# A change to a kernel

A Trainium2 kernel in raw Bass. Each change is traced through the code before it is run; then its result is given, and at the end why.

## The inputs

From the reference program:

~~~python
D_MODEL = 1024
BATCH = 1
SEQ = 256
DEPTH = 4
CHUNK = 64
N_MIXERS = 3
A_HEADS = 16
A_HEAD_DIM = D_MODEL // A_HEADS
A_LEFT_CHUNKS = 8
A_BAND = (A_LEFT_CHUNKS + 1) * CHUNK
A_REL_CLIP = 128
B_HEADS = 4
B_KEY_DIM = D_MODEL // 2
B_VAL_DIM = D_MODEL
B_HK = B_KEY_DIM // B_HEADS
B_HV = B_VAL_DIM // B_HEADS
B_GATE_RANK = 16
B_GATE_TAU = 16.0
C_HEADS = 8
C_HEAD_DIM = D_MODEL // (2 * C_HEADS)
C_Q_BLOCK = 128
T5_BUCKETS = 32
T5_MAX_DIST = 128
FFN_HIDDEN = ((8 * D_MODEL + 3 * 256 - 1) // (3 * 256)) * 256
DN_ALPHA = (2.0 * DEPTH) ** 0.25
DN_BETA = (8.0 * DEPTH) ** -0.25
N_A = (DEPTH + 2) // 3
N_B = (DEPTH + 1) // 3
N_C = DEPTH // 3
LN_EPS = 1e-5
RMS_EPS = 1e-6
DEPTH_2 = 1
N_MEM = 256
A_HEADS_2 = 8
A_HEAD_DIM_2 = 64
A_WIDTH = A_HEADS_2 * A_HEAD_DIM_2
IDX_HEADS = 8
IDX_DIM = 64
TOPK_MAX = 256
Q_BLOCK = 128
CONV_WIDTH = 512
CONV_K = 3
X_HEADS = 4
X_HEAD_DIM = D_MODEL // X_HEADS
D_FF = 2816
ROPE_THETA = 10000.0
EPS = 1e-6
_drawn_inputs = setup_inputs
def setup_inputs(seed=0):
    out = dict(first_inputs(seed))
    for name, value in second_inputs(seed + 1).items():
        if name != "x":
            out[name + "_2"] = value
    return out
def setup_inputs(seed=0):
    import zlib
    import numpy as np
    out = dict(_drawn_inputs(seed))
    spreads = {}
    factors = {'a_rel_bias': 4.552,
     'b_b_g': 3.72,
     'b_g_norm': 6.476,
     'c_lam_q2': 3.849,
     'c_lam_k2': 2.903,
     'c_g_norm': 7.308,
     'ffn2_pre_g_2': 2.928,
     'ffn2_post_g_2': 4.27}
    for name, (base, spread) in spreads.items():
        noise = np.random.default_rng([zlib.crc32(name.encode()), seed]).standard_normal(out[name].shape)
        drawn = base * np.exp(spread * noise) if base else spread * noise
        out[name] = __import__('jax').numpy.asarray(drawn.astype(out[name].dtype))
    for name, factor in factors.items():
        out[name] = (out[name] * factor).astype(out[name].dtype)
    return out
~~~

## The kernel

This version passes the check below. Parts that the changes do not touch are left out, as marked.

~~~python
import math
from contextlib import ExitStack
import numpy as np
import concourse.bass as bass
from concourse import mybir
F32 = mybir.dt.float32
F32R = mybir.dt.float32r
ALU = mybir.AluOpType
ACT = mybir.ActivationFunctionType
AX = mybir.AxisListType
P = 128
D = 1024
S = 256
NB = S // P
KD = D // P
CH = 64
FF = 2816
DEPTH = 4
ALPHA = (2.0 * DEPTH) ** 0.25
LN_EPS = 1e-5
RMS_EPS = 1e-6
MASKED = -1e30
TAKEN = -3e38
TOPK = 64
A_CLIP = 128
A_TAB = 2 * A_CLIP + 1
A_H = 16
C_H = 8
T5_N = 32
REL = 2 * S
UNIT = 2048
RAW_SLOTS = 3
SPLIT_SLOTS = 4
class Engine:
    def __init__(self, sem, name):
        self.sem, self.name, self.count, self.seen, self.program = sem, name, 0, {}, []
    def wait(self, after):
        for sem, value in after:
            key = sem.name
            if self.seen.get(key, 0) < value:
                self.seen[key] = value
                self.program.append((None, sem, value))
    def do(self, make, after=()):
        self.wait(after)
        self.count += 1
        self.program.append((make, self.sem, 1))
        return (self.sem, self.count)
    def quiet(self, make, after=()):
        self.wait(after)
        self.program.append((make, None, 0))
    def dma(self, sem, value, out, in_, after=()):
        self.wait(after)
        self.program.append((lambda e: e.dma_start(out, in_), sem, 16))
        return (sem, value)
    def emit(self, e):
        for make, sem, n in self.program:
            if make is None:
                e.wait_ge(sem, n)
            elif sem is None:
                make(e)
            else:
                make(e).then_inc(sem, n)
def build_program(nc, ins, out, stop=None):
    with ExitStack() as ctx:
        def semaphore(name):
            return ctx.enter_context(nc.semaphore(name))
        def sbuf(name, shape, dt=F32, scope=None):
            return (scope or ctx).enter_context(nc.sbuf_tensor(name, shape, dt))
        pe = Engine(semaphore("pe_done"), "pe")
        act = Engine(semaphore("act_done"), "act")
        dve = Engine(semaphore("dve_done"), "dve")
        pool = Engine(semaphore("pool_done"), "pool")
        sp = Engine(semaphore("sp_unused"), "sp")
# ... lines 74 to 84 left out
        bank = [ctx.enter_context(nc.psum_tensor(f"bank{i}", [P, 1024], F32)) for i in range(4)]
        def half(i):
            return bank[i // 2][:, 512 * (i % 2):512 * (i % 2) + 512]
        bank_free = [[] for _ in range(8)]
        one_shot = [0]
        def load(engine, name, out_ap, in_ap, after=()):
            one_shot[0] += 1
            return engine.dma(semaphore(f"dma_{name}"), 16, out_ap, in_ap, after)
        raw_sem = [semaphore(f"w_raw_full{i}") for i in range(RAW_SLOTS)]
        units = []
        def unit_F(w, row0, rows, c0, cols):
            src = w[row0:row0 + rows, c0:c0 + cols].rearrange("(t p) c -> p t c", p=P)
            units.append((src, rows // P, cols))
# ... lines 98 to 102 left out
        def issue_load():
            n = st.loaded
            src, tiles, cols = units[n]
            dst = raw[n % RAW_SLOTS][:, 0:tiles * cols].rearrange("p (t c) -> p t c", c=cols)
            sp.dma(raw_sem[n % RAW_SLOTS], 16 * (n // RAW_SLOTS + 1), dst, src,
                   st.split_done.get(n - RAW_SLOTS, ()))
            st.loaded += 1
        def issue_split():
            n = st.split
            _, tiles, cols = units[n]
            size = tiles * cols
            r, h, l = raw[n % RAW_SLOTS][:, 0:size], w_hi[n % SPLIT_SLOTS][:, 0:size], w_lo[n % SPLIT_SLOTS][:, 0:size]
            arrived = (raw_sem[n % RAW_SLOTS], 16 * (n // RAW_SLOTS + 1))
            free = [st.freed[n - SPLIT_SLOTS]] if n >= SPLIT_SLOTS else []
            hi = act.do(lambda e: e.activation(h, r, ACT.Copy), [arrived, *free])
            lo = dve.do(lambda e: e.tensor_tensor(l, r, h.bitcast(F32), ALU.subtract), [arrived, hi, *free])
            st.split_done[n] = [hi, lo]
            st.split += 1
            if st.loaded < len(units):
                issue_load()
        def pump(limit=SPLIT_SLOTS):
            while limit and st.split < len(units) and st.split < st.used + SPLIT_SLOTS:
                issue_split()
                limit -= 1
        def take(tiles, cols):
            n = st.used
            assert units[n][1:] == (tiles, cols), (n, units[n], tiles, cols)
            while st.split <= n:
                issue_split()
            parts = [x[n % SPLIT_SLOTS][:, 0:tiles * cols].rearrange("p (t c) -> p t c", c=cols) for x in (w_hi, w_lo)]
            st.used += 1
            return n, parts, st.split_done[n]
        PASSES = ((0, 0), (0, 1), (1, 0))
        def halves_F(aT, k0, tiles, cols, psum, ready, evacuate, pumps=2):
            held = []
            def step(m):
                if m == 0:
                    held.extend(take(tiles, cols))
                n, w, split = held
                after = [*split, *ready()]
                for t in range(tiles):
                    for i, (wi, ai) in enumerate(PASSES):
                        o, lhsT, rhs = psum[:, m, :], w[wi][:, t, m * P:(m + 1) * P], aT[ai][:, k0 + t, :]
                        start, stop = t == 0 and i == 0, t == tiles - 1 and i == 2
                        make = (lambda e, o=o, lhsT=lhsT, rhs=rhs, start=start, stop=stop:
                                e.matmul(o, lhsT, rhs, start=start, stop=stop))
                        if stop and m == cols // P - 1:
                            token = pe.do(make, after)
                        else:
                            pe.quiet(make, after)
                if m == cols // P - 1:
                    st.freed[n] = token
                    evacuate(token)
                    pump(pumps)
            return [lambda m=m: step(m) for m in range(cols // P)]
        def products_F(aT, k0, tiles, count, ready, evacuate, first_bank=0):
            steps = []
            for c in range(count):
                r = first_bank + c % 4
                ps = half(r).rearrange("p (m n) -> p m n", n=S)
                def done(token, c=c, r=r, ps=ps):
                    bank_free[r] = evacuate(c, ps, token)
                steps += halves_F(aT, k0, tiles, 256, ps, lambda r=r: [*ready, *bank_free[r]], done)
            return steps
        def rows_T(b, aT, unit, k0, tiles, cols, psum, first, last, after, halves=None):
            n, w, split = unit
            for c in (range((cols + 511) // 512) if halves is None else halves):
                width = min(512, cols - 512 * c)
                for t in range(tiles):
                    for i, (ai, wi) in enumerate(PASSES):
                        o = psum[c][:, 0:width]
                        lhsT = aT[ai][:, k0 + t, b * P:(b + 1) * P]
                        rhs = w[wi][:, t, 512 * c:512 * c + width]
                        start, stop = first and t == 0 and i == 0, last and t == tiles - 1 and i == 2
                        make = (lambda e, o=o, lhsT=lhsT, rhs=rhs, start=start, stop=stop:
                                e.matmul(o, lhsT, rhs, start=start, stop=stop))
                        if t == tiles - 1 and i == 2:
                            token = pe.do(make, [*split, *after])
                        else:
                            pe.quiet(make, [*split, *after])
            return token
        def opening_T(aT, steps, psums, ready, banks_ready, second, evacuate):
            held = []
            for s, step in enumerate(steps):
                held.append(take(*step[1:]))
                token = rows_T(0, aT, held[s], *step, psums[0], s == 0, s == len(steps) - 1, [*ready, *banks_ready(0)])
                if s == len(steps) - 2:
                    ready_1 = second()
            evacuate(0, token)
            for s, step in enumerate(steps):
                token = rows_T(1, aT, held[s], *step, psums[1], s == 0, s == len(steps) - 1, [*ready_1, *banks_ready(1)])
                st.freed[held[s][0]] = token
                if s == len(steps) - 1:
                    evacuate(1, token)
                pump(1)
        released = [[]]
        def closing_T(aT, steps, ready, norm, tail=3, banks=0, started=(), between=()):
            total, between = len(steps), list(between)
            norm.banks = banks
            psums = [[half(banks + 2 * b + c) for c in range(2)] for b in range(NB)]
            def go(b, unit, s, halves=None):
                bank = [] if s else [*bank_free[banks + 2 * b], *bank_free[banks + 2 * b + 1]]
                return rows_T(b, aT, unit, *steps[s], psums[b], s == 0, s == total - 1, [*ready(s), *bank], halves)
            begun = len(started)
            for s in range(begun, total - tail):
                unit = take(*steps[s][1:])
                for b in range(NB):
                    token = go(b, unit, s)
# ... lines 211 to 216 left out
            for s in range(max(begun, total - tail), total):
                unit = take(*steps[s][1:])
                held[0].append((unit, s))
                held[1].append((unit, s))
# ... lines 221 to 229 left out
                    if c == 1 and k == len(held[1]) - 1:
                        norm.hand_on(0)
                    token = go(1, unit, s, [c])
                    if c == 1:
                        st.freed[unit[0]] = token
                if c == 1:
                    released[0] = everything_before()
                    pump(1)
                norm.gather(1, c, token)
            norm.finish(1)
            pump(3)
        def everything_before():
            return [(e.sem, e.count) for e in (pe, act, dve, pool) if e.count]
        def rsqrt_of(col, token, eps, factor, scale=1.0):
            w = col.shape[1]
            k = scale ** -2
            t = dve.do(lambda e: e.tensor_scalar(col, col, factor * k, eps * k, ALU.mult, ALU.add), [token])
            return pool.do(lambda e: e.tensor_tensor(col, col, minus_half[:, 0:w], ALU.pow), [t, half_ready])
        def sum_of_squares(col, src, scratch, after):
            return act.do(lambda e: e.activation(scratch, src, ACT.Square, accum_out=col), after)
        def split_activation(hi, lo, src, after, free):
            a = act.do(lambda e: e.activation(hi, src, ACT.Copy), [*after, *free])
            b = dve.do(lambda e: e.tensor_tensor(lo, src, hi.bitcast(F32), ALU.subtract), [*after, a, *free])
            return [a, b]
        def to_feature_major(src, block, dst, ready, free, tiles=KD, t0=0, gain=None, banks=(4, 5), defer=None):
            if defer is not None:
                return lambda: to_feature_major(src, block, dst, ready, free, tiles, t0, gain, banks)
            tokens = []
            for q in range(0, tiles, 4):
                k = min(4, tiles - q)
                bk = banks[(q // 4) % len(banks)]
                ps = half(bk)[:, 0:k * P].rearrange("p (t n) -> p t n", n=P)
                for j in range(k):
                    make = (lambda e, ps=ps, j=j, q=q: e.transpose(ps[:, j, :], src[:, (q + j) * P:(q + j + 1) * P], ident[:, :]))
                    after = [*(ready if len(ready) != tiles // 4 else ready[0:q // 4 + 1]), *bank_free[bk], ident_ready]
                    if j == k - 1:
                        t = pe.do(make, after)
                    else:
                        pe.quiet(make, after)
                hi = dst[0][:, t0 + q:t0 + q + k, block * P:(block + 1) * P]
                lo = dst[1][:, t0 + q:t0 + q + k, block * P:(block + 1) * P]
                if gain is None:
                    got = split_activation(hi, lo, ps, [t], free)
                    bank_free[bk] = got
                else:
                    g = gain[0][:, q:q + k].unsqueeze(2).to_broadcast([P, k, P])
                    turn = scratch_turn[0]
                    scratch_turn[0] = 1 - turn
                    scaled = gain_scratch[:, turn, 0:k, :]
                    s = dve.do(lambda e, ps=ps, g=g, scaled=scaled: e.tensor_tensor(scaled, ps, g, ALU.mult),
                               [t, *gain[1], *scratch_free[turn]])
                    bank_free[bk] = [s]
                    got = split_activation(hi, lo, scaled, [s], free)
                    scratch_free[turn] = got
                tokens += got
            return tokens
        gain_scratch = sbuf("gain_scratch", [P, 2, 4, P])
        scratch_free, scratch_turn = [[], []], [0]
        ident_ready = load(sp, "ident", ident[:, :], ins["c_ident"])
        x_rows = ins["x"].rearrange("o (b p) d -> p (o b) d", p=P)
        x_ready = [load(sp, f"x{b}", resid[:, b, :], x_rows[:, b, :]) for b in range(NB)]
        half_ready = pool.do(lambda e: e.memset(minus_half[:, :], -0.5))
        FT = FF // 256
        def units_cols_F(w, c0, n, rows=D):
            for c in range(n):
                unit_F(w, 0, rows, c0 + c * 256, 256)
        def units_rows_T(w, rows, c0=0, cols=D):
            tiles = UNIT // cols
            for k in range(0, rows, tiles * P):
                unit_F(w, k, min(tiles * P, rows - k), c0, cols)
        def units_qkv(w):
            units_rows_T(w, D, 2 * D, D)
            for g in range(4):
                for c0 in (0, D):
                    unit_F(w, 0, D, c0 + g * 256, 256)
        def units_ffn(wg, g0, wu, u0, wd):
            for c in range(FT):
                unit_F(wg, 0, D, g0 + c * 256, 256)
                unit_F(wu, 0, D, u0 + c * 256, 256)
            units_rows_T(wd, FF)
        def plan():
            for i in range(DEPTH):
                if i % 3 == 0:
                    units_qkv(ins["a_w_qkv"][i // 3])
                    units_rows_T(ins["a_w_o"][i // 3], D)
                elif i == 1:
                    w = ins["b_w_in"][0]
                    units_rows_T(w, D, D, D)
                    units_cols_F(w, 512, 2)
                    units_rows_T(w, D, 2 * D, D)
                    units_cols_F(w, 0, 2)
                    units_rows_T(ins["b_w_o"][0], D)
                else:
                    units_qkv(ins["c_w_qkv"][0])
                    units_rows_T(ins["c_w_o"][0], D)
                w = ins["ffn_w_gate_up"][i]
                units_ffn(w, 0, w, FF, ins["ffn_w_down"][i])
            units_ffn(ins["ffn1_w1_2"][0], 0, ins["ffn1_w3_2"][0], 0, ins["ffn1_w2_2"][0])
            w = ins["w_in_2"][0]
            units_rows_T(w, D, 0, D)
            unit_F(w, 0, D, 1024, 200)
            units_cols_F(w, 2760, 8)
            units_cols_F(w, 1736, 4)
# ... lines 333 to 345 left out
        def load_gain(which, name, row, width=D):
            dst = (gain_g, gain_b)[which][:, 0:width]
            src = bass.AP(tensor=row.tensor, offset=row.offset, ap=[[0, P], [1, width]])
            return load(sp, name, dst, src, gain_free[which])
        def vectors(name, width, parts=P):
            t = sbuf(f"cols_{name}", [parts, width])
            return t, load(act, f"cols_{name}", t[:, :], ins[name])
# ... lines 353 to 356 left out
        ext_dram = {"a0": nc.dram_tensor("ext_a0", [A_H, REL], F32, kind="Internal").ap(),
                    "a1": nc.dram_tensor("ext_a1", [A_H, REL], F32, kind="Internal").ap(),
                    "c": nc.dram_tensor("ext_c", [C_H, REL], F32, kind="Internal").ap()}
# ... lines 360 to 392 left out
        def load_bias(name, dst, key, heads, order, after):
# ... lines 394 to 401 left out
            for b in range(NB):
                c0 = b * P + P * (b + 1) - CH
                tokens.append(pool.do(lambda e, c0=c0: e.memset(dst[P - CH:P, :, c0:c0 + CH], MASKED), [*tokens, (pool.sem, pool.count)]))
            return tokens
        out_rows = out.rearrange("o (b p) d -> p (o b) d", p=P)
# ... lines 407 to 413 left out
        def acc_ready(b):
            return [*bank_free[2 * b], *bank_free[2 * b + 1]]
        def steps_T(rows, cols=D, k0=0):
            tiles = UNIT // cols
            return [(k, min(tiles, rows // P - k), cols) for k in range(k0, rows // P, tiles)]
        def both(pair):
            return [*pair[0], *pair[1]]
        make_bias_rows = bias_rows()
        class Norm:
            to_xT = True
            banks = 0
            def hand_on(self, b):
                if self.to_xT:
                    src, token = self.next_input[b]
                    xT_ready[b] = to_feature_major(src, b, xT, token, xT_free[b], gain=self.gain)
                    (resid_read if self.gain is None else work_free)[b] = list(xT_ready[b])
        class LayerNorm(Norm):
            gain = None
            def __init__(self, name, i, then=None):
                self.g = load_gain(0, f"{name}_g{i}", ins[f"{name}_g"][i])
                self.b = load_gain(1, f"{name}_b{i}", ins[f"{name}_b"][i])
                self.sums, self.next_input, self.then = [[], []], [None, None], then
                if then:
                    self.gain = pre_gain[then]
            def gather(self, b, c, done):
                sl = slice(512 * c, 512 * c + 512)
                t = dve.do(lambda e: e.scalar_tensor_tensor(work[:, b, sl], resid[:, b, sl], ALPHA, half(self.banks + 2 * b + c), op0=ALU.mult, op1=ALU.add),
                           [done, *resid_token[b], *work_free[b]])
                bank_free[self.banks + 2 * b + c] = [t]
                self.sums[b].append(dve.do(lambda e: e.bn_stats(stats[:, b, 6 * c:6 * c + 6], work[:, b, sl]), [t, *stats_free[b]]))
            def finish(self, b):
# ... lines 445 to 447 left out
                r = rsqrt_of(var, t, LN_EPS, 1.0)
                got = []
                for c in range(2):
                    sl = slice(512 * c, 512 * c + 512)
                    got.append(dve.do(lambda e, sl=sl: e.scalar_tensor_tensor(wk[:, sl], wk[:, sl], mean, gain_g[:, sl],
                                                                              op0=ALU.subtract, op1=ALU.mult), [t, self.g]))
                fin = []
                for c in range(2):
                    sl = slice(512 * c, 512 * c + 512)
                    fin.append(dve.do(lambda e, sl=sl: e.scalar_tensor_tensor(resid[:, b, sl], wk[:, sl], var, gain_b[:, sl],
                                                                              op0=ALU.mult, op1=ALU.add), [got[c], r, self.b, *resid_read[b]]))
                gain_free[0], gain_free[1] = got, fin
                work_free[b] = stats_free[b] = resid_token[b] = fin
                self.next_input[b] = (resid[:, b, :], fin)
                if self.then:
                    self.next_input[b] = (work[:, b, :], pre_norm(resid, b, fin))
        def pre_norm(src, b, ready):
            row, wk, s = src[:, b, :], work[:, b, :], stats[:, b, :]
            t = sum_of_squares(s[:, 0:1], row, wk, [*ready, *work_free[b], *stats_free[b]])
            r = rsqrt_of(s[:, 0:1], t, RMS_EPS, 1.0 / D)
            n = dve.do(lambda e: e.tensor_scalar(wk, row, s[:, 0:1], None, ALU.mult), [r, t])
            stats_free[b] = [n]
            return [n]
        class PostNorm(Norm):
            def __init__(self, name, factor, then):
                self.g = load_gain(0, name, ins[name][0])
                self.factor, self.sq, self.next_input = factor, [[], []], [None, None]
                self.to_xT = then is not None
                self.gain = pre_gain[then] if then else None
            def gather(self, b, c, done):
                sl = slice(512 * c, 512 * c + 512)
                self.sq[b].append(sum_of_squares(stats[:, b, c:c + 1], half(self.banks + 2 * b + c), work[:, b, sl], [done, *work_free[b], *stats_free[b]]))
            def finish(self, b):
                row, wk, s = resid[:, b, :], work[:, b, :], stats[:, b, :]
                t = dve.do(lambda e: e.tensor_tensor(s[:, 2:3], s[:, 0:1], s[:, 1:2], ALU.add), self.sq[b])
                r = rsqrt_of(s[:, 2:3], t, RMS_EPS, 1.0 / D, scale=self.factor)
                parts, fin = [], []
                for c in range(2):
# ... lines 486 to 496 left out
        def ffn(name, before, arena_free, norm):
# ... lines 498 to 503 left out
            def gate(r, psg, psu, tg, tu):
                a = act.do(lambda e: e.activation(sg[:, r, :], half(psg), ACT.Silu), [tg, *sg_free[r]])
                bank_free[psg] = [a]
                h = dve.do(lambda e: e.tensor_tensor(hf[:, r, :], half(psu), sg[:, r, :], ALU.mult), [tu, a, *hf_free[r]])
                bank_free[psu] = sg_free[r] = [h]
                return h
            units_0 = []
            late = []
            for b in range(NB):
# ... lines 513 to 524 left out
                h = gate(b, 2 * b, 2 * b + 1, tg, token)
                got = to_feature_major(hf[:, b, :], b, hT, [h], arena_free, tiles=4, banks=(4 + b,), defer=True)
                late.append(got)
            x_all = both(xT_ready)
            pending = []
            for c in range(2, FT):
                r = c % 2
                for k in range(2):
# ... lines 533 to 537 left out
                    def evac(token, k=k, r=r):
                        pending.append(token)
                    bk = 2 * k + r
                    for step in halves_F(xT, 0, KD, 256, half(bk).rearrange("p (m n) -> p m n", n=S),
                                         lambda bk=bk: [*x_all, *bank_free[bk]], evac):
                        step()
                tg, tu = pending
                pending = []
                h = gate(r, r, 2 + r, tg, tu)
                src = hf[:, r, :].rearrange("p (m n) -> p m n", n=S)
                got = split_activation(hT[0][:, 2 * c:2 * c + 2, :], hT[1][:, 2 * c:2 * c + 2, :], src, [h], arena_free)
                hf_free[r] = got
                h_ready[c] = got
            xT_free[0] = xT_free[1] = [tu]
            closing_T(hT, steps_T(FF), lambda s: h_ready[s], norm, banks=4)
            scope.close()
        def reversed_block(ap):
            step, n = ap.ap[-1]
            return bass.AP(tensor=ap.tensor, offset=ap.offset + step * (n - 1), ap=[*ap.ap[:-1], [-step, n]])
        def queries_backwards(ap):
            return [reversed_block(ap[:, :, b * P:(b + 1) * P]) for b in range(NB)]
        class Soft:
            def __init__(self, name, scope):
                self.p = sbuf(f"{name}_p", [P, 2, 4, S], scope=scope)
                self.s = sbuf(f"{name}_s", [P, 2, 16], scope=scope)
                self.pT = sbuf(f"{name}_pT", [P, 2, 2, 4, P], scope=scope)
                self.p_free, self.pT_free = [[], []], [[], []]
        def softmax(soft, r, slots, nk, logits):
            p, s = soft.p[:, r, 0:slots, 0:nk], soft.s[:, r, :]
            m = dve.do(lambda e: e.reduce_max(s[:, 0:slots], p, AX.X), logits)
            m = dve.do(lambda e: e.tensor_scalar(s[:, 4:4 + slots], s[:, 0:slots], -1.0, None, ALU.mult), [m])
            ex = [act.do(lambda e, i=i: e.activation(p[:, i, :], p[:, i, :], ACT.Exp, bias=s[:, 4 + i:5 + i],
                                                     accum_out=s[:, 8 + i:9 + i]), [m]) for i in range(slots)]
            return ex
        def reciprocals(soft, r, slots, ex):
            s = soft.s[:, r, :]
            return dve.do(lambda e: e.reciprocal(s[:, 12:12 + slots], s[:, 8:8 + slots]), ex)
        def normalise(soft, r, slots, nk, ex):
            rc = reciprocals(soft, r, slots, ex)
            p, s = soft.p[:, r, 0:slots, 0:nk], soft.s[:, r, :]
            return [dve.do(lambda e, i=i: e.tensor_scalar(p[:, i, :], p[:, i, :], s[:, 12 + i:13 + i], None, ALU.mult),
                           [rc, ex[i]]) for i in range(slots)]
        def transpose_p(soft, r, slots, nkb, src, ready, banks, backwards=False):
            got = []
            for kb in range(nkb):
                bk = banks[kb]
                ps = half(bk)[:, 0:slots * P].rearrange("p (i n) -> p i n", n=P)
                for i in range(slots):
                    make = lambda e, ps=ps, i=i, kb=kb: e.transpose(ps[:, i, :], src[:, i, kb * P:(kb + 1) * P], ident[:, :])
                    if i == slots - 1:
                        t = pe.do(make, [*ready, *bank_free[bk]])
                    else:
                        pe.quiet(make, [*ready, *bank_free[bk]])
                dst = soft.pT[:, r, kb, 0:slots, :]
                if backwards:
                    dst = reversed_block(dst)
                if kb == 0:
                    c = act.do(lambda e, dst=dst, ps=ps: e.activation(dst, ps, ACT.Copy), [t, *soft.pT_free[r]])
                else:
                    c = dve.do(lambda e, dst=dst, ps=ps: e.tensor_copy(dst, ps), [t, *soft.pT_free[r]])
                bank_free[bk] = [c]
                got.append(c)
            return got, t
        SLOTS = (0, 2, 1, 3)
        def interleaved(jobs, score, transpose, values, fill):
# ... lines 603 to 618 left out
        def groups_qkv(name, arena_free, before, scope, after_v):
# ... lines 620 to 623 left out
            def second():
                before.hand_on(1)
                return xT_ready[1]
            vt = []
            def evacuate(b, done):
                for c in range(2):
                    make = ((lambda e, b=b, c=c: e.activation(v[:, b, 512 * c:512 * c + 512], acc_T[b][c], ACT.Copy)) if c else
                            (lambda e, b=b, c=c: e.tensor_copy(v[:, b, 512 * c:512 * c + 512], acc_T[b][c])))
                    t = (act if c else dve).do(make, [done, *arena_free])
                    bank_free[2 * b + c] = [t]
                    vt.append(t)
            opening_T(xT, steps_T(D), acc_T, xT_ready[0], acc_ready, second, evacuate)
            after_v()
            def evac(c, ps, token):
                g, dst = c // 2, (qT, kT)[c % 2][:, (c // 2) % 2, :, :]
                free = [token, *arena_free, *(qk_free[g - 2] if g >= 2 else [])]
                if c % 2 == 0:
                    u = [act.do(lambda e, d=d, b=b: e.activation(d, ps[:, :, b * P:(b + 1) * P], ACT.Copy), free)
                         for b, d in enumerate(queries_backwards(dst))]
                else:
                    u = [act.do(lambda e: e.activation(dst, ps, ACT.Copy), free)]
                qk_ready[g] += u
                if c == 7:
                    xT_free[0] = xT_free[1] = [token]
                return u
            steps = products_F(xT, 0, KD, 8, both(xT_ready), evac)
            return qT, kT, v, vt, steps, qk_ready, qk_free
        def out_fill(aT, a_tokens, plan):
            started = []
            def step(s, b):
                if s == len(started):
                    started.append((take(2, D), [0, 1]))
                unit, left = started[s]
                bank = [] if s else acc_ready(b)
                token = rows_T(b, aT, unit, 2 * s, 2, D, acc_T[b], s == 0, False, [*both(a_tokens[s]), *bank])
                left.remove(b)
                if not left:
                    st.freed[unit[0]] = token
                    pump(2)
            return [lambda s=s, b=b: step(s, b) for s, b in plan], started
        def mixer_a(j, arena_free, before, norm):
# ... lines 665 to 667 left out
            soft = Soft(name, scope)
            aT = [sbuf(f"{name}_oT_hi", [P, KD, S], F32R, scope), sbuf(f"{name}_oT_lo", [P, KD, S], F32R, scope)]
            order = [(lambda dst, g=g, e=e: dst[:, 4 * g + 2 * e:4 * g + 2 * e + 2, :], 4 * g + e, [[2 * REL, 2]])
                     for g in range(A_H // 4) for e in range(2)]
            bias_ready = []
            if j == 0:
                def after_v():
                    make_bias_rows()
                    bias_ready.extend(load_bias(f"{name}_bias", bias, name, A_H, order, arena_free))
            else:
                bias_ready.extend(load_bias(f"{name}_bias", bias, name, A_H, order, arena_free))
                after_v = lambda: None
            qT, kT, v, vt, steps, qk_ready, qk_free = groups_qkv(name, arena_free, before, scope, after_v)
            a_tokens = [[[], []] for _ in range(4)]
            jobs = [(g, b) for g in range(A_H // 4) for b in range(NB)]
# ... lines 683 to 700 left out
                def finish():
                    ready[n] = normalise(soft, r, 4, nk, ex)
                return finish
            def transpose(n):
                g, b = jobs[n]
                ready[n], tp = transpose_p(soft, n % 2, 4, b + 1, soft.p[:, n % 2], ready[n], (6, 7), backwards=True)
                soft.p_free[n % 2] = [tp]
            def values(n):
# ... lines 709 to 719 left out
                cols = slice(b * P, (b + 1) * P)
                a_tokens[g][b] = bank_free[6] = split_activation(aT[0][:, 2 * g:2 * g + 2, cols], aT[1][:, 2 * g:2 * g + 2, cols],
                                                                 ps, [t], arena_free)
            attention_and_out(steps, score, transpose, values, aT, a_tokens, norm)
            scope.close()
        def attention_and_out(steps, score, transpose, values, aT, a_tokens, norm):
            for _ in range(5):
                steps.pop(0)()
            out_steps, started = out_fill(aT, a_tokens, [(0, 0), (0, 1), (1, 0), (1, 1), (2, 0)])
            def fill(n, place):
                for _ in range({-2: 1, -1: 2}.get(n, 1)):
                    if n < 4:
                        steps.pop(0)()
                    elif out_steps:
                        out_steps.pop(0)()
            interleaved(8, score, transpose, values, fill)
            assert not steps and not out_steps
            closing_T(aT, steps_T(D), lambda s: both(a_tokens[s]), norm, started=started)
        def mixer_b(arena_free, before, norm):
            H = 4
            NC = S // CH
# ... lines 741 to 762 left out
            gn_ready = load(sp, "b_g_norm", gn[:, :], bass.AP(tensor=row.tensor, offset=row.offset, ap=[[0, P], [1, 256]]))
            m = pool.do(lambda e: e.memset(keep[:, :], 1.0), [*arena_free, (pool.sem, pool.count)])
            keep_ready = pool.do(lambda e: e.memset(keep[:, :].rearrange("p (n c) -> p n c", c=CH)[:, :, 0:1], 0.0), [m])
            def second():
                before.hand_on(1)
                return xT_ready[1]
            vt = []
            def evacuate(b, done):
                for c in range(2):
                    t = act.do(lambda e, b=b, c=c: e.activation(v[:, b, 512 * c:512 * c + 512], acc_T[b][c], ACT.Copy), [done, *arena_free])
                    bank_free[2 * b + c] = [t]
                    vt.append(t)
            opening_T(xT, steps_T(D), acc_T, xT_ready[0], acc_ready, second, evacuate)
            done = [None, None]
            x_all = both(xT_ready)
            xf_ready = dve.do(lambda e: e.tensor_tensor(xf, xT[0][:, :, :].bitcast(F32), xT[1][:, :, :].bitcast(F32), ALU.add),
                              [*x_all, *both(work_free)])
            kt_ready = []
            def evac_k(c, ps, token):
                u = act.do(lambda e: e.activation(kT[:, 2 * c:2 * c + 2, :], ps, ACT.Copy), [token, *arena_free])
                kt_ready.append(u)
                return [u]
            k_steps = products_F(xT, 0, KD, 2, x_all, evac_k)
            k_steps.pop(0)()
            k_steps.pop(0)()
# ... lines 788 to 796 left out
            for s in range(-1, 4):
                if s >= 0:
                    unit = take(*r_steps[s][1:])
                    for b in range(NB):
                        done[b] = rows_T(b, xT, unit, *r_steps[s], acc_T[b], s == 0, s == 3, [*x_all, *(acc_ready(b) if s == 0 else [])])
                    st.freed[unit[0]] = done[1]
                else:
                    for h in range(H):
# ... lines 805 to 809 left out
                    t = dve.do(lambda e: e.scalar_tensor_tensor(t1[:, :, :], z[:, :, :], -1.0, z[:, :, :], op0=ALU.mult, op1=ALU.max), [*zt, *arena_free])
                    t = act.do(lambda e: e.activation(t1[:, :, :], t1[:, :, :], ACT.Exp, scale=-1.0), [t])
                    t = act.do(lambda e: e.activation(t1[:, :, :], t1[:, :, :], ACT.Ln, bias=1.0), [t])
                    t = dve.do(lambda e: e.scalar_tensor_tensor(la[:, :, :], z[:, :, :], 0.0, t1[:, :, :], op0=ALU.min, op1=ALU.subtract), [t])
# ... lines 814 to 834 left out
            def evac_q(c, ps, token):
                u = act.do(lambda e: e.activation(qT[:, 2 * c:2 * c + 2, :], ps, ACT.Copy, scale=P ** -0.5), [token, *arena_free])
                qt_ready.append(u)
                return [u]
# ... lines 839 to 870 left out
            def readout(n):
                b, rows = n // 2, slice(CH * (n % 2), CH * (n % 2) + CH)
                for h in range(H):
                    o = bank[b][rows, 256 * h:256 * h + 256]
                    u = pe.do(lambda e, h=h, o=o: e.matmul(o, qT[:, h, n * CH:(n + 1) * CH], state[:, n % 2, h, :],
                                                           start=True, stop=True), [*states[n], *qt_ready, *acc_ready(b)])
                read[n % 2] = outs[b] = [u]
            normed = []
            def norm_block(b):
                wk, s = work[:, b, :], stats[:, b, :]
                o = bank[b][:, :].rearrange("p (h e) -> p h e", h=H)
                w3 = wk.rearrange("p (h e) -> p h e", h=H)
                sq = [sum_of_squares(s[:, h:h + 1], o[:, h, :], w3[:, h, :], [*outs[b], *work_free[b], *stats_free[b]]) for h in range(H)]
                r = rsqrt_of(s[:, 0:H], sq[-1], RMS_EPS, 1.0 / 256)
                parts = [dve.do(lambda e, h=h: e.scalar_tensor_tensor(
                    w3[:, h, :], o[:, h, :], s[:, h:h + 1], gn[:, :], op0=ALU.mult, op1=ALU.mult), [r, gn_ready, *sq]) for h in range(H)]
                bank_free[2 * b] = bank_free[2 * b + 1] = parts
                stats_free[b] = parts
                normed.append([dve.do(lambda e, sl=sl: e.tensor_tensor(wk[:, sl], wk[:, sl], rs[:, b, sl], ALU.mult), [*parts, *rt])
                               for sl in (slice(0, 512), slice(512, D))])
# ... lines 891 to 909 left out
        class XTNorm:
            def __init__(self, norm):
                self.norm = norm
            def gather(self, b, c, done):
                xT_free[b] = [done]
                self.norm.banks = self.banks
                self.norm.gather(b, c, done)
            def finish(self, b):
                self.norm.finish(b)
            def hand_on(self, b):
                self.norm.hand_on(b)
# ... lines 921 to 934 left out
            def broadcast(name, dst, width):
                row = ins[name][0]
                return load(sp, name, dst, bass.AP(tensor=row.tensor, offset=row.offset, ap=[[0, P], [1, width]]), arena_free)
# ... lines 938 to 940 left out
            def after_v():
                t = dve.do(lambda e: e.tensor_tensor(lam4[:, 0:3:2, :], lam4[:, 0:3:2, :], lam4[:, 1:4:2, :], ALU.mult), lr)
                t = dve.do(lambda e: e.reduce_sum(lam[:, 0:2], lam4[:, 0:3:2, :], AX.X), [t, *arena_free])
                t = act.do(lambda e: e.activation(lam[:, 2:4], lam[:, 0:2], ACT.Exp), [t])
                t = dve.do(lambda e: e.tensor_tensor(lam[:, 4:5], lam[:, 2:3], lam[:, 3:4], ALU.subtract), [t])
                lam_ready.append(dve.do(lambda e: e.tensor_scalar(lam[:, 5:6], lam[:, 4:5], lambda_init, -1.0, ALU.add, ALU.mult), [t]))
# ... lines 947 to 971 left out
                def finish():
                    rc = reciprocals(soft, r, 4, ex)
                    p, s = soft.p[:, r], soft.s[:, r, :]
                    f = dve.do(lambda e: e.tensor_scalar(s[:, 14:16], s[:, 14:16], lam[:, 5:6], None, ALU.mult), [rc, *lam_ready])
                    ready[n] = []
                    for q in range(2):
                        u = dve.do(lambda e, q=q: e.tensor_scalar(p[:, 2 + q, 0:nk], p[:, 2 + q, 0:nk], s[:, 14 + q:15 + q], None, ALU.mult), [f, ex[2 + q]])
                        ready[n].append(dve.do(lambda e, q=q, u=u: e.scalar_tensor_tensor(
                            p[:, q, 0:nk], p[:, q, 0:nk], s[:, 12 + q:13 + q], p[:, 2 + q, 0:nk], op0=ALU.mult, op1=ALU.add), [u, rc, ex[q]]))
                return finish
            def transpose(n):
                g, b = jobs[n]
                ready[n], tp = transpose_p(soft, n % 2, 2, b + 1, soft.p[:, n % 2], ready[n], (6, 7), backwards=True)
                soft.p_free[n % 2] = [tp]
            def out_transpose(n):
                g, b = jobs[n]
                a_tokens[g][b] = o_free[n % 2] = to_feature_major(o_norm[:, n % 2, :], b, aT, normed[n], arena_free, tiles=2, t0=2 * g, banks=(7,))
# ... lines 989 to 1015 left out
        def mixer_dsa(arena_free, before, norm, then):
            H = 8
# ... lines 1018 to 1041 left out
            def second():
                before.hand_on(1)
                return xT_ready[1]
            pt = [[], []]
            def evacuate(b, done):
                for c in range(2):
                    t = act.do(lambda e, b=b, c=c: e.activation(proj[:, b, 512 * c:512 * c + 512], acc_T[b][c], ACT.Copy), [done, *arena_free])
                    bank_free[2 * b + c] = [t]
                    pt[b].append(t)
# ... lines 1051 to 1082 left out
            def fill(k):
                for _ in range(k):
                    if f_steps:
                        f_steps.pop(0)()
# ... lines 1087 to 1130 left out
            def top_keys(b):
                nk = P * (b + 1)
                u, cur = scored[b], score[:, b, 0:nk]
                for k in range(TOPK // 8):
                    m8 = dve.do(lambda e, cur=cur: e.max(top8[:, :], cur), [u])
                    u = dve.do(lambda e, cur=cur: e.match_replace(left[:, 0:nk], top8[:, :], cur, TAKEN), [m8, *left_free])
                    cur = left[:, 0:nk]
                u = dve.do(lambda e, b=b: e.tensor_scalar(mask[:, b, 0:nk], left[:, 0:nk], TAKEN, -MASKED, ALU.is_equal, ALU.mult), [u])
                left_free[:] = [u]
                u = dve.do(lambda e, b=b: e.scalar_tensor_tensor(mask[:, b, 0:nk], mask[:, b, 0:nk], MASKED, causal[:, b, 0:nk],
                                                                 op0=ALU.add, op1=ALU.add), [u])
                mask_t.append(u)
# ... lines 1143 to 1183 left out
                def finish():
                    ready[n] = normalise(soft, r, 4, nk, ex)
                return finish
            def transpose(n):
                b, g = jobs[n]
                ready[n], tp = transpose_p(soft, n % 2, 4, b + 1, soft.p[:, n % 2], ready[n], (6, 7))
                soft.p_free[n % 2] = [tp]
# ... lines 1191 to 1205 left out
            def fill_jobs(n, place):
                if n == -1:
                    top_keys(1)
                fill({-2: 1, -1: 3}.get(n, 2))
# ... lines 1210 to 1221 left out
            def evac_a(c, ps, t):
                dst = sig[:, 2 * c:2 * c + 2, :]
                ya.append(dve.do(lambda e: e.tensor_tensor(dst, dst, ps, ALU.mult), [t, *ga_t]))
                return [ya[-1]]
            def evac_b(c, ps, t):
                dst = sigb[:, 2 * c:2 * c + 2, :]
                u = dve.do(lambda e: e.tensor_tensor(dst, dst, ps, ALU.mult), [t, *gbb_t])
                yb.append(dve.do(lambda e: e.tensor_tensor(dst, dst, sig[:, 2 * c:2 * c + 2, :], ALU.add), [u, ya[c]]))
                if c == 3:
                    xT_free[0] = xT_free[1] = [t]
                if c != 2:
                    for k in ((c,) if c < 2 else (2, 3)):
                        sl = slice(2 * k, 2 * k + 2)
                        merged.extend(split_activation(xT[0][:, sl, :], xT[1][:, sl, :], sigb[:, sl, :], [yb[k]], both(xT_free)))
                return [u]
# ... lines 1237 to 1242 left out
        class CrossAttention:
            def __init__(self):
                self.scope = ExitStack()
                arr = lambda name, shape, dt=F32: sbuf(f"x_{name}", shape, dt, self.scope)
                self.mem = arr("mem", [P, NB, D])
                self.mT = [arr("memT_hi", [P, KD, S], F32R), arr("memT_lo", [P, KD, S], F32R)]
                self.qT, self.kT, self.v = arr("qT", [P, KD, S]), arr("kT", [P, KD, S]), arr("v", [P, NB, D])
                self.soft = Soft("x", self.scope)
# ... lines 1251 to 1261 left out
                def transposes(b, t0):
                    columns = (gain[:, t0:t0 + 4], got)
                    self.m_ready += to_feature_major(mem[:, b, t0 * P:(t0 + 4) * P], b, self.mT, [normed[b]], arena_free, tiles=4, t0=t0,
                                                     gain=columns, banks=(6 + t0 // 4,))
                return [lambda b=b, t0=t0: transposes(b, t0) for b in range(NB) for t0 in (0, 4)]
            def run(self, before, norm):
                mT, qT, kT, v, soft, free = self.mT, self.qT, self.kT, self.v, self.soft, self.arena_free
                qk = []
                def evac_to(dst):
                    def evac(c, ps, t):
                        u = act.do(lambda e: e.activation(dst[:, 2 * c:2 * c + 2, :], ps, ACT.Copy), [t, *free])
                        qk.append(u)
                        return [u]
                    return evac
# ... lines 1276 to 1278 left out
                vt = []
                def evacuate(b, done):
                    for c in range(2):
                        t = dve.do(lambda e, b=b, c=c: e.tensor_copy(v[:, b, 512 * c:512 * c + 512], acc_T[b][c]), [done, *free])
                        bank_free[2 * b + c] = [t]
                        vt.append(t)
# ... lines 1285 to 1305 left out
                    def finish():
                        ready[n] = normalise(soft, r, 2, S, ex)
                    return finish
                def transpose(n):
                    ready[n], tp = transpose_p(soft, n % 2, 2, 2, soft.p[:, n % 2], ready[n], (6, 7))
                    soft.p_free[n % 2] = [tp]
# ... lines 1312 to 1327 left out
                def fill(n, place):
                    if q_steps:
                        q_steps.pop(0)()
                        q_steps.pop(0)()
                    elif out_steps and n >= 2:
                        out_steps.pop(0)()
# ... lines 1334 to 1341 left out
        def run_layers():
# ... lines 1343 to 1369 left out
            cross = []
            def then(free):
                cross.append(CrossAttention())
                return cross[0].norm_memory(free)
# ... lines 1374 to 1385 left out
            def __init__(self, make):
                self.make, self.norm = make, None
            def gather(self, *args):
                self.norm = self.norm or self.make()
                self.norm.banks = self.banks
                self.norm.gather(*args)
            def finish(self, b):
                self.norm.finish(b)
            def hand_on(self, b):
                self.norm.hand_on(b)
# ... lines 1396 to 1426 left out
AS_COLUMNS = ("ffn1_pre_g_2", "mix_pre_g_2", "mem_g_2", "xattn_pre_g_2", "ffn2_pre_g_2", "b_b_g")
def laid_out(inputs):
    arrays = {}
    for name, a in inputs.items():
        a = np.asarray(a)
        if name in AS_COLUMNS:
            a = a.reshape(-1, P).T
        elif name == "conv_w_2":
            a = a[0].reshape(3, -1, P).transpose(2, 1, 0)
        arrays[name] = np.ascontiguousarray(a)
    return arrays | constants()
def kernel(**inputs):
    import concourse.bacc as bacc
    from concourse.bass_utils import run_bass_kernel_spmd
    nc = bacc.Bacc("TRN2", target_bir_lowering=False, num_devices=1)
    arrays = laid_out(inputs)
    ins = {n: nc.dram_tensor(n, a.shape, mybir.dt.from_np(a.dtype), kind="ExternalInput").ap() for n, a in arrays.items()}
    out = nc.dram_tensor("out", (1, S, D), F32, kind="ExternalOutput").ap()
    build_program(nc, ins, out)
    r = run_bass_kernel_spmd(nc, [arrays], core_ids=[0])
    return r.results[0]["out"]
~~~

## The check

Each version is built for the chip and then run in the instruction-level simulator with its race detector on. The run must end, and the outputs must be finite and agree with the reference within bounds. A version can fail by a data race, a semaphore race, a deadlock, NaN or inf, wrong values, a read of memory that it has not written, or a refusal by the build. The simulator fills memory that was never written with NaN and refuses most reads of bytes that still belong to an earlier tile.

## Change 1, to the kernel above

~~~diff
--- before.py
+++ after.py
@@ -155,14 +155,14 @@
                     evacuate(token)
                     pump(pumps)
             return [lambda m=m: step(m) for m in range(cols // P)]
-        def products_F(aT, k0, tiles, count, ready, evacuate, first_bank=0):
+        def products_F(aT, k0, tiles, count, ready, evacuate, first_bank=0, pumps=2):
             steps = []
             for c in range(count):
                 r = first_bank + c % 4
                 ps = half(r).rearrange("p (m n) -> p m n", n=S)
                 def done(token, c=c, r=r, ps=ps):
                     bank_free[r] = evacuate(c, ps, token)
-                steps += halves_F(aT, k0, tiles, 256, ps, lambda r=r: [*ready, *bank_free[r]], done)
+                steps += halves_F(aT, k0, tiles, 256, ps, lambda r=r: [*ready, *bank_free[r]], done, pumps)
             return steps
         def rows_T(b, aT, unit, k0, tiles, cols, psum, first, last, after, halves=None):
             n, w, split = unit
@@ -272,19 +272,16 @@
                     got = split_activation(hi, lo, ps, [t], free)
                     bank_free[bk] = got
                 else:
-                    g = gain[0][:, q:q + k].unsqueeze(2).to_broadcast([P, k, P])
-                    turn = scratch_turn[0]
-                    scratch_turn[0] = 1 - turn
-                    scaled = gain_scratch[:, turn, 0:k, :]
-                    s = dve.do(lambda e, ps=ps, g=g, scaled=scaled: e.tensor_tensor(scaled, ps, g, ALU.mult),
-                               [t, *gain[1], *scratch_free[turn]])
-                    bank_free[bk] = [s]
-                    got = split_activation(hi, lo, scaled, [s], free)
-                    scratch_free[turn] = got
+                    for j in range(k):
+                        g = gain[0][:, q + j:q + j + 1]
+                        a = act.do(lambda e, ps=ps, g=g, hi=hi, j=j: e.activation(hi[:, j, :], ps[:, j, :], ACT.Copy, scale=g), [t, *gain[1], *free])
+                    for j in range(k):
+                        g = gain[0][:, q + j:q + j + 1]
+                        d = dve.do(lambda e, ps=ps, g=g, hi=hi, lo=lo, j=j: e.scalar_tensor_tensor(
+                            lo[:, j, :], ps[:, j, :], g, hi[:, j, :].bitcast(F32), op0=ALU.mult, op1=ALU.subtract), [a, *gain[1], *free])
+                    bank_free[bk] = got = [a, d]
                 tokens += got
             return tokens
-        gain_scratch = sbuf("gain_scratch", [P, 2, 4, P])
-        scratch_free, scratch_turn = [[], []], [0]
         ident_ready = load(sp, "ident", ident[:, :], ins["c_ident"])
         x_rows = ins["x"].rearrange("o (b p) d -> p (o b) d", p=P)
         x_ready = [load(sp, f"x{b}", resid[:, b, :], x_rows[:, b, :]) for b in range(NB)]
~~~

### Trace

1. The diff in order.
- Hunk 1: `products_F` gains `pumps=2` and hands it to `halves_F(..., done, pumps)`. It touches only the weight-pump count.
- Hunk 2: in the `gain` branch of `to_feature_major`, the DVE multiply into `gain_scratch` and the following `split_activation` become k ACT copies with `scale=g` from PSUM into `hi`, then k DVE `scalar_tensor_tensor` from PSUM and `hi` into `lo`. `bank_free[bk]` and `got` become `[a, d]`. Banks are 4 and 5 by default, or 6 and 7 for the memory transposes.
- Also in hunk 2: `gain_scratch` (2·4·128·4 = 4096 bytes per partition), `scratch_free` and `scratch_turn` are removed.

2. Hunk 1. `halves_F(aT, k0, tiles, cols, psum, ready, evacuate, pumps=2)` takes `pumps` as its eighth positional argument. The call gives aT, k0, tiles, 256, ps, the lambda, done, pumps: eight in the right order. Visible callers pass no `pumps`, so `pump(2)` runs after each unit as before. The weight stream keeps its order.

3. Shapes for q=0, tiles=8: k=4 and `ps` is [128, 4, 128] in bank 4. `hi` is `dst[0][:, 0:4, block*128:...]`. For j=0..3, `hi[:, j, :]` and `ps[:, j, :]` are [128, 128], and `g = gain[0][:, j:j+1]` is [128, 1]. For q=4 the bank is 5 and g runs over columns 4..7. A memory job passes `gain[:, t0:t0 + 4]` with tiles=4, so q=0 only and columns 0..3 of that slice. These are the same columns that the removed broadcast used for tile t0+j.

4. Are the closures bound to the right j? Both lambdas carry `ps=ps, g=g, hi=hi, j=j`, and the second also `lo=lo`. They run later in `emit`, with the defaults frozen. No late binding remains.

5. Does ACT start after the transposes? Transposes j=0..2 are `quiet` and j=3 gives t. Each ACT copy waits for t. The tensor engine page of the Trainium skill says that matmuls, of which a transpose is one mode, start and complete in program order, so t covers all four. The gain load tokens `gain[1]` are waited for too, so `g` is written before ACT reads it.

6. Does DVE wait for enough? `a` holds only the token of the fourth ACT copy, say act count A+4, after A+1..A+3. Each copy increments the same semaphore on completion, so reaching A+4 needs all four increments. Every `d` waits for that value and so sees all of `hi`. The first d for j=0 also waits for it, which is later than needed but sound.

7. `d` no longer lists t although it reads `ps`. ACT copy A+4 waited for t before it ran, and d waits for A+4, so the PE write is ordered through ACT. The kernel already has such a chain in `norm_block`, where the DVE parts wait on `sq` rather than `outs`; here the order follows from the semaphore chain itself.

8. PSUM bank conflict? ACT and DVE both read bank 4 now. The PSUM page of the Trainium skill warns that even read against read on one bank and quadrant collides. The split into two loops decides this: DVE's first read of bank 4 waits for the fourth ACT read. While DVE reads bank 4, ACT may go on to q=4, which is bank 5, and PE may transpose into bank 5. Those are different banks. For `banks=(6,)` or `(7,)` there is one q per call, and the next call on that bank waits in PE for `bank_free`.

9. Is the bank released correctly? `bank_free[bk] = got = [a, d]`, where a is the last ACT count and d the last DVE count. Any next writer waits for both, and both readers have then finished. Earlier the bank was released after the single DVE multiply; the release is now later, not earlier.

10. Destination reuse. `free` is on every ACT copy and every DVE write. For `hand_on` it is `xT_free[b]`, the last matmuls that read xT, so the WAR on both halves is held.

11. Consumers of the tokens. `tokens += got` adds two entries per q, four for tiles=8, as `split_activation` gave. The list starts empty and is its own object, so aliasing `bank_free[bk]` with `got` mutates nothing. PE reads of xT wait for a and d of both q. In `hand_on`, `work_free[b] = list(xT_ready[b])`: the work rows are read only by the transposes, and a implies t. Nothing is released early.

12. Legality of the ACT copy. Scale may be a [128,1] pointer operand by the scalar engine page of the Trainium skill, with PSUM input. Output to an F32R `hi` through `ACT.Copy` is an existing form. Whether the builder restricts a pointer scale with Copy is not shown; the kernel itself uses Copy only with the float `scale=P ** -0.5`. This stays a small residual risk.

13. Legality of the DVE operation. in0 is PSUM, in1 is SBUF `hi` viewed as F32, and the scalar is SBUF [128,1]: only one tensor comes from PSUM. `norm_block` has the same operand kinds. All start at partition 0, so the different-quadrant hazard does not arise. The argument order (out, in0, scalar, in1, op0, op1) matches that in `gather`.

14. Values. Before: s = ps·g, hi = round(s), lo = s − hi. Now hi = round(ps·g) on ACT with the default zero bias, and lo = (ps·g) − hi on DVE. If ACT rounds the product slightly differently on its way into F32R, `lo` absorbs it, since it subtracts the hi actually stored. hi + lo still equals the product to the split's precision.

15. Deadlock? Every wait names a token returned by an earlier-built instruction, and each engine runs its list in build order. The new ACT waits name t, which precedes them; DVE waits name a. No cycle can form.

16. Removed names. The printed code has no other use of `gain_scratch`, `scratch_free` or `scratch_turn`, which were defined locally for this branch. Omitted lines (norm_memory, mixer_c and others) cannot be read for them. Space falls by 4 KiB, so no allocation becomes tighter.

17. Weighing. No fault was found. The riskiest new access is the DVE read of the PSUM bank that ACT also reads; the wait on `a`, taken from the last of the ACT loop, closes it. What remains is acceptance of a pointer scale with Copy. The forecast is a pass.

Verdict before the run: it passes the check (chance of passing: 93 in 100).

### Result

The version passed the check.

## Why change 1 passed

A near version failed with a data race:

~~~text
PsumBankConflict: PSUM bank conflict (core 0): DVE READ(bank2) and the earlier Activation READ(bank2) both use PSUM bank 4, partitions 0-31, and nothing orders them: the earlier instruction is Activation instruction #586 and engine DVE is only synchronized with Activation instructions through #583.
Prior Instruction I-15838 : ACT Activation out=[dt.float32r@xT_hi_set+768:[[2048, 128], [1, 128]]] in=[dt.float32@bank2_set+384:[[1024, 128], [1, 128]], 0, dt.float32@cols_ffn1_pre_g_2_set+3:[[8, 128], [1, 1]], 0] func=ActivationFunctionType.Copy  update:S[act_done]++1
[cut]
~~~

From that version to this one:

~~~diff
--- before.py
+++ after.py
@@ -273,11 +273,12 @@
                     bank_free[bk] = got
                 else:
-                    got = []
                     for j in range(k):
                         g = gain[0][:, q + j:q + j + 1]
                         a = act.do(lambda e, ps=ps, g=g, hi=hi, j=j: e.activation(hi[:, j, :], ps[:, j, :], ACT.Copy, scale=g), [t, *gain[1], *free])
-                        got = [a, dve.do(lambda e, ps=ps, g=g, hi=hi, lo=lo, j=j: e.scalar_tensor_tensor(
-                            lo[:, j, :], ps[:, j, :], g, hi[:, j, :].bitcast(F32), op0=ALU.mult, op1=ALU.subtract), [a, *gain[1], *free])]
-                    bank_free[bk] = got
+                    for j in range(k):
+                        g = gain[0][:, q + j:q + j + 1]
+                        d = dve.do(lambda e, ps=ps, g=g, hi=hi, lo=lo, j=j: e.scalar_tensor_tensor(
+                            lo[:, j, :], ps[:, j, :], g, hi[:, j, :].bitcast(F32), op0=ALU.mult, op1=ALU.subtract), [a, *gain[1], *free])
+                    bank_free[bk] = got = [a, d]
                 tokens += got
             return tokens
~~~

The riskiest place is the PSUM bank that two engines now read. In the `gain` branch, ACT copies `ps[:, j, :]` into `hi` and DVE reads the same `ps[:, j, :]` again for `lo`. The PSUM page of the Trainium skill states that two engines on one bank and quadrant collide, reads against reads included. The rule in play is therefore by bank, not by address.

The version keeps the two apart with two loops. All k ACT copies are issued first, and every DVE `scalar_tensor_tensor` waits on `a`, which after the loop is the token of the last copy. So no ACT read of that bank is open when DVE starts. `bank_free[bk] = got = [a, d]` holds the next transposes until both have finished.

The near version had one loop. The DVE operation for j waited only for the ACT copy of the same j, so copy j+1 could read the bank at the same time. Its message shows this: Activation instruction #586 reads `bank2_set+384` with `cols_ffn1_pre_g_2_set+3`, which is j=3, and DVE is synchronized only through #583, three copies earlier, which is j=0. Both use bank 4.

On a chip. No chip run of this version is shown, and a pass in the simulator leaves that open.

The trace in hindsight. The forecast was right. Step 8 decided it: "DVE's first read of bank 4 waits for the fourth ACT read", with step 6 showing that the wait covers all four copies and step 9 the release of the bank. One side remark is false: step 6 calls the first DVE wait "later than needed but sound". The data of `hi` for j=0 needs only the first copy, but the bank needs the fourth; with the shorter wait the near version failed. Step 12's doubt, a pointer scale with `ACT.Copy`, is settled for the build and simulator by the pass. Step 16 rested in part on left-out lines for the removed names; the build settles it.

To carry over. When a change makes ACT and DVE both read one PSUM bank and quadrant in per-slice instructions, check that each read of one engine is ordered against each read of the other (here the first DVE read waits for the last ACT read), even where the columns are disjoint or only read.
